# A change to a kernel

A Trainium2 kernel in raw Bass. Each change is traced through the code before it is run; then its result is given, and at the end why.

## The inputs

From the reference program:

~~~python
D_MODEL = 1024
BATCH = 1
SEQ = 512
DEPTH = 2
CONV_DIM = 512
CONV_WIDTH = 3
RET_HEADS = 4
RET_HEAD_DIM = 128
RET_DIM = RET_HEADS * RET_HEAD_DIM
GLA_HEADS = 4
GLA_KEY_HEAD_DIM = 64
GLA_VAL_HEAD_DIM = 128
GLA_KEY_DIM = GLA_HEADS * GLA_KEY_HEAD_DIM
GLA_VAL_DIM = GLA_HEADS * GLA_VAL_HEAD_DIM
GLA_GATE_RANK = 16
GLA_GATE_TAU = 16.0
N_BRANCHES = 3
CHUNK = 64
D_FF = (((8 * D_MODEL + 2) // 3 + 255) // 256) * 256
ROPE_BASE = 10000.0
EPS = 1e-6
IN_COLS = 3 * CONV_DIM + 4 * RET_DIM + 2 * GLA_KEY_DIM + 2 * GLA_VAL_DIM + GLA_GATE_RANK + N_BRANCHES * D_MODEL
DEPTH_2 = 1
HEAD_DIM = 64
D_MIX = D_MODEL
N_HEADS_A = (D_MIX // 2) // HEAD_DIM
N_KV_A = 2
N_HEADS_B = (D_MIX // 2) // HEAD_DIM
DILATED_CONFIGS = ((128, 1), (512, 4), (2048, 16))
Q_BLOCK = 128
GRID_W = 64
ROPE_THETA = 10000.0
D_FF_2 = 2816
NEG_INF = -1e30
A_Q = N_HEADS_A * HEAD_DIM
A_KV = N_KV_A * HEAD_DIM
B_QKV = N_HEADS_B * HEAD_DIM
QKV_COLS = A_Q + 2 * A_KV + 3 * B_QKV
def setup_inputs(seed=0):
    out = dict(first_inputs(seed))
    for name, value in second_inputs(seed + 1).items():
        if name != "x":
            out[name + "_2"] = value
    return out
def setup_inputs(seed=0):
    import zlib
    import numpy as np
    out = dict(_drawn_inputs(seed))
    spreads = {}
    factors = {'ffn1_pre_g_2': 7.795,
     'ffn1_post_g_2': 8.0,
     'mix_pre_g_2': 4.294,
     'mix_post_g_2': 21.3,
     'q_norm_g_2': 8.0,
     'k_norm_g_2': 8.0,
     'ffn2_pre_g_2': 36.863,
     'ffn2_post_g_2': 51.389}
    for name, (base, spread) in spreads.items():
        noise = np.random.default_rng([zlib.crc32(name.encode()), seed]).standard_normal(out[name].shape)
        drawn = base * np.exp(spread * noise) if base else spread * noise
        out[name] = __import__('jax').numpy.asarray(drawn.astype(out[name].dtype))
    for name, factor in factors.items():
        out[name] = (out[name] * factor).astype(out[name].dtype)
    return out
~~~

## The kernel

This version passes the check below. Parts that the changes do not touch are left out, as marked.

~~~python
import math
from contextlib import ExitStack
import numpy as np
import concourse.bass as bass
from concourse import mybir
F32 = mybir.dt.float32
F32R = mybir.dt.float32r
I32 = mybir.dt.int32
U32 = mybir.dt.uint32
ACT = mybir.ActivationFunctionType
ALU = mybir.AluOpType
AX = mybir.AxisListType
CONSTS = 16 * 4
EXP_LN = "natural_log_exp_and_others"
P = 128
T = 512
TT = T // P
D = 1024
KD = D // P
LAYERS = 2
EPS = 1e-6
CONV, RET, GKEY, GVAL, RANK = 512, 512, 256, 512, 16
HEADS = 4
DFF = 2816
FT = DFF // P
HD = 64
NEG = -1e30
LEVELS = (1, 128, 64, 32, 16, 8, 4, 2, 256, 512)
MASKED = LEVELS[1:8]
HALF = P // 2
Q_IN = 6
Q_S = 4
TH = T // 2
LAG = 2
# ... lines 35 to 41 stand in the diff
AHEAD = RING - 1
N_HEAD = 40
# ... lines 44 to 52 left out
N_QKV = 18
# ... lines 54 to 61 left out
P_CONV, P_RETGN, P_GLAGN, P_BA, P_WGA = 32, 44, 48, 52, 54
N_PAR = P_WGA + KD * RANK
H_FIRST, H_F1POST, H_MPRE, H_MPOST, H_F2PRE, H_F2POST, H_QN, H_KN = 0, 8, 16, 24, 32, 40, 48, 49
# ... lines 65 to 72 stand in the diff
    def n(self, p):
        return self.quads * 4 + (self.s + p)
# ... lines 75 to 82 left out
class Outs:
    def __init__(self, quads, s=0):
        self.quads, self.s = quads, s
    def bank(self, e):
        return (self.s + e) % 4
    def uses(self, e):
        return self.quads + (self.s + e) // 4
# ... lines 90 to 92 left out
    def __init__(self, sem, per, credit=0):
        self.sem, self.per, self.credit = sem, per, credit
    def upto(self, inst, n):
        return inst * self.per + (self.credit + n)
class Use:
    def __init__(self, mem, drained, filled, n):
# ... lines 99 to 105 stand in the diff
        if h >= 1:
            layer += [(f"out{3 + h}", 7)]
        if h >= 2:
            layer += [(f"var{2 + h}", 6)]
    layer += [("out7", 7), ("var6", 6), ("var7", 6), ("post0a", 7), ("post0b", 7), ("pre1", 7), ("post1a", 7), ("post1b", 7)]
# ... lines 111 to 115 left out
    for key, b in layer:
        table[key] = (b, used[b])
# ... lines 118 to 120 left out
    for key, b in second:
        table[key] = (b, used[b])
        used[b] += 1
    return table, per
def build(nc, dram):
    ctx = ExitStack()
    with ctx:
        top = [(nc.sbuf_base + 127) // 128 * 128]
        def place(name, shape, dt=F32, offset=None):
            size = 4 * math.prod(shape[1:])
            if offset is None:
                offset = top[0]
                top[0] += (size + 31) // 32 * 32
                assert top[0] <= nc.sbuf_usable_end, name
            return nc.alloc_sbuf_tensor_at(name, shape, dt, offset=offset)
        x = place("x", [P, KD, T])
        u_hi_at = top[0]
        u_hi = place("u_hi", [P, KD, T], F32R)
        u_lo = place("u_lo", [P, KD, T], F32R)
        raw = place("raw", [P, RAW, BLK])
        w_hi = place("w_hi", [P, RING, BLK], F32R)
        w_lo = place("w_lo", [P, RING, BLK], F32R)
        sq_consts = place("sq_consts", [P, N_SQ, P])
        gla_masks = place("gla_masks", [P, len(MASKED), HALF])
        ret_cos = place("ret_cos", [P, T])
        ret_sin = place("ret_sin", [P, T])
        r = place("r", [P, T])
        r_tm = place("r_tm", [P, TT])
        acc = place("acc", [P, T])
        par_all = place("par_all", [P, LAYERS, N_PAR])
        par = place("par", [P, N_PAR])
        par2 = place("par2", [P, N_PAR2])
        inv_freq = place("inv_freq", [P, 1])
        wa2_all = place("wa2_all", [2 * RANK, LAYERS, GKEY])
        wa2 = place("wa2", [2 * RANK, GKEY])
        v_sum = place("v_sum", [P, TT, HEADS])
# ... lines 157 to 163 stand in the diff
        KB = 1024
        place("arena", [P, 88 * KB // 4])
        def region(name, shape, kb, dt=F32):
            assert kb * KB + 4 * math.prod(shape[1:]) <= 88 * KB, name
            return place(name, shape, dt, arena + int(kb * KB))
        sq_x = region("sq_x", [P, KD, T], 0)
        mix_out = region("mix_out", [P, KD, T], 0)
        ffn_out = place("ffn_out", [P, KD, T], F32, u_hi_at)
# ... lines 172 to 174 left out
        s_diag = region("s_diag", [P, HEADS, T], 16)
        s_off = region("s_off", [P, HEADS, 768], 24)
        g_v = region("g_v", [P, TT, GVAL], 36)
        ga_t = region("ga_t", [2 * RANK, T], 44)
        hn_r = region("hn_r", [P, 2, T], 44)
        g_cum = region("g_cum", [P, 2, T], 48)
# ... lines 181 to 188 stand in the diff
        c_b = region("c_b", [P, T], 79)
        z_b = region("z_b", [P, 2, T], 81)
        rot_in = region("rot_in", [P, 2, T], 48)
        rot_s = region("rot_s", [P, 2, T], 52)
        y_b = region("y_b", [P, HEADS, T], 48)
        y_c = region("y_c", [P, HEADS, T], 56)
        r_q = region("r_q", [P, HEADS, T], 64)
        r_k = region("r_k", [P, HEADS, T], 72)
        r_v = region("r_v", [P, TT, RET], 80)
        ret_mask = region("ret_mask", [P, HEADS, T], 36)
# ... lines 199 to 209 left out
        a_v = region("a_v", [P, TT, P], 10)
        a_lo = region("a_lo", [P, 5, T], 0, F32R)
        a_hi = [region("a_q_hi", [P, 4, T], 36, F32R)[:, j, :] for j in range(4)] + [place("a_k_hi", [P, T], F32R, scratch_at)[:, :]]
# ... lines 213 to 234 left out
        ps = [ctx.enter_context(nc.psum_tensor(f"bank{b}", [P, T], F32)) for b in range(8)]
# ... lines 236 to 250 left out
        drained = [sem(f"drained{b}") for b in range(8)]
        filled = [sem(f"filled{b}") for b in range(8)]
        def ev(name, per, credit=0):
            return Event(sem(name), per, credit)
# ... lines 255 to 259 left out
        r_done = ev("r_done", 3)
# ... lines 261 to 266 left out
        zeroed = ev("zeroed", 4)
        ga_split = ev("ga_split", 2)
        z_abs = ev("z_abs", 2)
        z_exp = ev("z_exp", 2)
# ... lines 271 to 280 stand in the diff
        y_hi = ev("y_hi", 12)
        y_lo = ev("y_lo", 12)
# ... lines 283 to 312 left out
        def side(key, li=None):
            b, n = side_table[key]
            return Use(ps[b], drained[b], filled[b], n if li is None else li * side_per[b] + n)
# ... lines 316 to 330 left out
        def pe_block(pe, bl, p, ou, e, in_hi, in_lo, k0=0, kn=KD, first=True, last=True, each_k=None):
# ... lines 332 to 335 left out
            for k in range(kn):
# ... lines 337 to 339 left out
                mm = three(ps[b][:, :], w_hi[:, s, w], w_lo[:, s, w], in_hi[:, k0 + k, :], in_lo[:, k0 + k, :],
# ... lines 341 to 369 left out
        def pe_sums_pre(pe, key, s, li=None):
# ... lines 371 to 374 left out
        def pe_sums_half(pe, key, s, hf, paired, li=None):
# ... lines 376 to 388 left out
            def add(i, hf, ks):
                cols, b = token_half(hf), bl.slot(i)
                if hf == 0 and K_ORDER[0] in ks:
                    pe.wait_ge(lo_split, bl.n(i) + (RAW + 1))
                    pe.wait_ge(drained[ou.bank(i)], ou.uses(i) + 1)
                for k in ks:
                    pe.wait_ge(u_lo_ev.sem, u_lo_ev.upto(s, hf * KD + K_ORDER.index(k) + 1))
                    w = slice(k * P, (k + 1) * P)
                    mm = three(ps[ou.bank(i)][:, cols], w_hi[:, b, w], w_lo[:, b, w], u_hi[:, k, cols], u_lo[:, k, cols],
                               k == K_ORDER[0], k == K_ORDER[-1])
                    if hf == 1 and k == K_ORDER[-1]:
                        mm.then_inc(block_done, 1)
# ... lines 401 to 411 left out
        def pe_down_end(pe, bl, p, ou, e, key, s, li=None):
# ... lines 413 to 433 left out
        def pe_project_end(pe, bl, p, ou, e, in_hi, in_lo, key, s, li=None):
# ... lines 435 to 451 left out
        def pe_sums_tm(pe, key, li=None):
# ... lines 453 to 480 left out
        def act_rsqrt(act, key, li=None, half=False):
# ... lines 482 to 488 left out
        def act_rsqrt_half(act, key, hf, li=None, half=False):
# ... lines 490 to 533 left out
        def act_rsqrt_tm(act, key, li=None):
# ... lines 535 to 629 left out
        def pe_ffn(pe, s, f, bl, ou, pre, post, li=None, more=True):
# ... lines 631 to 654 left out
        def act_ffn(act, s, f, bl, ou, pre, post, li=None, half=False, next_gains=None):
# ... lines 656 to 680 left out
        def dve_ffn(dve, s, f, bl, ou, post_gains, next_gains=None):
            def up(j):
                b, o = turn(bl, ou, j, N_UP, N_UP)
                for i in range(2):
                    if not isinstance(j, int) or i > 0:
                        dve_split(dve, b, 2 * i + AHEAD)
                    else:
                        dve_split(dve, b, 1 + AHEAD)
                        dve.wait_ge(r_done.sem, r_done.upto(s, 1))
# ... lines 690 to 698 left out
                    dve.wait_ge(drained[o.bank(2 * i + 1)], o.uses(2 * i + 1) + 2)
# ... lines 700 to 707 left out
            for m in range(KD - 1):
                for q in range(3):
                    dve_split(dve, b1, 3 * m + q + AHEAD)
# ... lines 711 to 725 stand in the diff
            return slice(HD * (h % 2), HD * (h % 2) + HD)
        def tok(i, n=1):
            return slice(i * P, (i + n) * P)
# ... lines 729 to 749 left out
        def _(sp):
# ... lines 751 to 753 left out
            def load(bl, p, col, size):
                if isinstance(col, int):
                    src = dram["weights"][:, col:col + size]
                else:
                    src = dram["weights"][:, bass.ds(sp.snap(col), size)]
                sp.wait_ge(lo_split, bl.n(p) + 1)
                sp.dma_start(raw[:, bl.raw(p), 0:size], src).then_inc(raw_in[bl.raw(p)], 16)
            def ffn(bl, col):
# ... lines 762 to 765 left out
                with sp.Fori(0, DOWN_TURNS) as j:
                    at = 0
# ... lines 768 to 771 left out
            with sp.Fori(0, LAYERS) as li:
                bl, col = Blocks(li * (N_LAYER // 4)), li * COLS_LAYER
                for i in range(N_HEAD):
                    load(bl, i, col + i * BLK, BLK)
                    if i == RV + 3:
                        src = side("out3", li)
                        sp.wait_ge(src.drained, src.n + 2)
                        sp.dma_start(ret_mask[:, :, :], dram["ret_mask"]).then_inc(masks_in, 16)
                with sp.Fori(0, GATE_TURNS) as j:
                    at = N_HEAD * BLK
                    for i in range(N_GATE):
                        size = BLK if i % 2 == 0 else BLK // 2
# ... lines 784 to 793 left out
            for i in range(N_QKV + KD):
                load(bl, i, col + i * BLK, BLK)
                if i == RING:
                    sp.wait_ge(r_done.sem, r_done.upto(4, 3))
# ... lines 798 to 802 left out
            for i in range(2 * KD):
                k, cols = K_ORDER[i % KD], token_half(i // KD)
                sp.wait_ge(x_ready.sem, x_ready.upto(7, i + 1))
                sp.dma_start(dram["out"][:, k, cols], x[:, k, cols]).then_inc(stored, 16)
            sp.wait_ge(stored, 16 * 2 * KD)
        @block.gpsimd
        def _(pool):
            credits = [(lo_split, RAW), (block_done, RING)] + [(d, 1) for d in drained]
            for i, (free, n) in enumerate(credits):
                nc.gpsimd.memset(wait_cell[:, i:i + 1], 0.0).then_inc(free, n)
            nc.gpsimd.memset(warm_r[:, :].bitcast(F32), 0.0).then_inc(warm_set, 1)
            for i in range(X_PARTS):
                pool.wait_ge(x_in[i], 16)
                c = len(credits) + i
                last = KD if i == X_PARTS - 1 else 0
# ... lines 818 to 832 stand in the diff
                    pool.wait_ge(rot_c.sem, rot_c.upto(li, i + 1))
                    nc.gpsimd.tensor_tensor(to, to, rot_s[:, i % 2, :], ALU.add).then_inc(rot_y.sem, 1)
# ... lines 835 to 881 stand in the diff
                pe.wait_ge(use.drained, use.n + 1)
                nc.tensor.matmul(use.mem[:, :], r_k[:, h, tok(0)], r_q[:, h, :], start=True, stop=True).then_inc(use.filled, 1)
                use = side(f"s{h}1", li)
                pe.wait_ge(use.drained, use.n + 1)
                nc.tensor.matmul(use.mem[:, 0:384], r_k[:, h, tok(1)], r_q[:, h, tok(1, 3)], start=True, stop=True)
                nc.tensor.matmul(use.mem[:, 384:512], r_k[:, h, tok(3)], r_q[:, h, tok(3)], start=True, stop=True).then_inc(use.filled, 1)
                use = side(f"s{h}2", li)
                pe.wait_ge(use.drained, use.n + 1)
                nc.tensor.matmul(use.mem[:, 0:256], r_k[:, h, tok(2)], r_q[:, h, tok(2, 2)], start=True, stop=True).then_inc(use.filled, 1)
            def ret_out(h, li):
                for i in range(3):
                    src = side(f"s{h}{i}", li)
                    pe.wait_ge(src.drained, src.n + 2)
# ... lines 895 to 899 left out
                for kt, a, b in ((0, 0, 512), (1, 512, 896), (2, 896, 1152), (3, 1152, 1280)):
                    mm = nc.tensor.matmul(use.mem[:, tok(kt, TT - kt)], r_v[:, kt, tok(h)], s[:, a:b], start=kt == 0, stop=kt == 3)
                mm.then_inc(use.filled, 1)
# ... lines 903 to 907 left out
            def layer(li):
# ... lines 909 to 920 left out
                for k in range(KD):
                    nc.tensor.matmul(use.mem[:, :], ga_w[:, k, :], u_hi[:, k, :], start=k == 0, stop=False)
                    mm = nc.tensor.matmul(use.mem[:, :], ga_w[:, k, :], u_lo[:, k, :], start=False, stop=k == KD - 1)
                mm.then_inc(use.filled, 1)
                pe_values(pe, bl, GV, ou, GV)
                src = side("ga", li)
                pe.wait_ge(src.drained, src.n + 2)
                pe.wait_ge(par_done.sem, par_done.upto(li, 2))
                for t in range(2):
# ... lines 930 to 944 stand in the diff
                        gla_out(i - 1, li)
# ... lines 946 to 948 left out
                for h in range(HEADS):
# ... lines 950 to 962 left out
                with pe.Fori(0, GATE_TURNS) as j:
                    b, o = turn(bl.on(N_HEAD), ou.on(N_HEAD), j, N_GATE, N_GATE)
                    for i in range(N_GATE // 2):
                        pe_block(pe, b, 2 * i, o, 2 * i, u_hi, u_lo)
                        pe.wait_ge(y_lo.sem, y_lo.upto(li, 12 if i % 3 == 2 else 8))
# ... lines 968 to 1034 left out
            def turn_probs(u):
# ... lines 1036 to 1038 left out
                for j in range(TT):
                    mm = nc.tensor.transpose(use.mem[:, tok(j)], prob[:, u % 4, tok(j)], ident_c)
                mm.then_inc(use.filled, 1)
            def weigh(p):
# ... lines 1043 to 1048 left out
                for h in range(2):
                    src = side(f"pt{2 * p + h}")
# ... lines 1051 to 1054 left out
                for j in range(TT):
                    for h in range(2):
                        v, c = (a_v, HD * h) if dense else (d_v, HD * (2 * t + h))
                        mm = nc.tensor.matmul(use.mem[head_rows(h), tok(it)], v[:, j, c:c + HD], prob_t[:, (2 * p + h) % 4, tok(j)],
# ... lines 1059 to 1079 left out
        def _(act):
            def head_copy(n, li):
# ... lines 1082 to 1086 left out
                nc.scalar.activation(y, use.mem[:, :], ACT.Copy).then_inc(use.drained, 1)
                src = side(f"out{n}", li)
                act.wait_ge(src.drained, src.n + 2)
                nc.scalar.activation(sq_h[n % 2][:, :], y, ACT.Square).then_inc(hn_sq.sem, 1)
            def head_rsqrt(n, li):
# ... lines 1092 to 1094 left out
                    act.wait_ge(hn_y.sem, hn_y.upto(li, n - 1))
                nc.scalar.activation(hn_r[:, n % 2, :], use.mem[:, :], ACT.Ln, scale=1.0 / P, bias=EPS).then_inc(use.drained, 1)
# ... lines 1097 to 1112 stand in the diff
                    act.wait_ge(block_done, bl.n(p + 3) + (RING + 1))
                    nc.scalar.activation(to[:, t, :], use.mem[:, :], ACT.Copy, scale=r_tm[:, t:t + 1]).then_inc(use.drained, 1)
            def gate_silu(g, ou, li):
                act.wait_ge(drained[ou.bank(GR + g)], ou.uses(GR + g) + 2)
                nc.scalar.activation(tgate[g % 2][:, :], tgate[g % 2][:, :], ACT.Silu).then_inc(silu_g.sem, 1)
            def y_high(n, li):
                if n < 4:
                    act.wait_ge(conv_y.sem, conv_y.upto(li, n + 1))
                    to, of = ya_hi, c_a[:, :]
                else:
                    act.wait_ge(y_gated.sem, y_gated.upto(li, n - 3))
                    to, of = (yc_hi, y_c[:, n % 4, :]) if n < 8 else (yb_hi, y_b[:, n % 4, :])
                nc.scalar.activation(to[:, n % 4, :], of, ACT.Copy).then_inc(y_hi.sem, 1)
            def rotate(i, ou, li):
                act.wait_ge(drained[ou.bank(RQ + i)], ou.uses(RQ + i) + 2)
                if i >= 2:
                    act.wait_ge(rot_y.sem, rot_y.upto(li, i - 1))
                for to, of in ((0, HALF), (HALF, 0)):
                    act.dma_start(rot_s[to:to + HALF, i % 2, :], rot_in[of:of + HALF, i % 2, :]).then_inc(rot_moved[i % 2], 16)
            def layer(li):
                bl, ou, s = Blocks(li * (N_LAYER // 4)), layer_outs(li), li * 2
                def split(i):
# ... lines 1135 to 1146 stand in the diff
                values(bl, GV, ou, GV, g_v)
                for t in range(2):
                    act.wait_ge(z_abs.sem, z_abs.upto(li, t + 1))
                    nc.scalar.activation(z_a[t][:, :], z_a[t][:, :], ACT.Exp).then_inc(z_exp.sem, 1)
                for t in range(2):
                    act.wait_ge(z_exp.sem, z_exp.upto(li, t + 1))
# ... lines 1153 to 1168 stand in the diff
                    if i <= 4:
                        head_copy(i - 1, li)
# ... lines 1171 to 1177 left out
                for h in range(HEADS):
# ... lines 1179 to 1260 left out
            for i in range(18):
# ... lines 1262 to 1269 left out
                if i == 5:
# ... lines 1271 to 1273 left out
                    for t in range(TT):
                        last = nc.scalar.activation(a_v[:, t, :], use.mem[:, tok(t)], ACT.Copy, scale=r_tm[:, t:t + 1])
# ... lines 1276 to 1278 left out
                if 2 <= i < 15:
# ... lines 1280 to 1287 left out
                    for q in range(4):
                        to, of = 32 * q, 32 * (q ^ 1)
# ... lines 1290 to 1293 left out
            for p in range(33):
                for h in range(2):
                    u = 2 * p + h
                    if p < 32:
                        e = N_QKV + u
                        act.wait_ge(maxed.sem, maxed.upto(0, u + 1))
                        if u >= 4:
                            old = side(f"pt{u - 4}")
                            act.wait_ge(old.filled, old.n + 1)
                            act.wait_ge(inv_done.sem, inv_done.upto(0, p - 1))
                        b = ou.bank(e)
                        nc.scalar.activation(prob[:, u % 4, :], ps[b][:, :], ACT.Exp, bias=row_max[:, u % 4:u % 4 + 1],
                                             scale=1.0 if p < 16 else -1.0, accum_out=row_sum[:, u % 4:u % 4 + 1]).then_inc(drained[b], 1)
                if p >= 1:
                    for h in range(2):
                        v = 2 * (p - 1) + h
                        if turned_by_act(v):
# ... lines 1311 to 1314 left out
                            nc.scalar.activation(prob_t[:, v % 4, :], use.mem[:, :], ACT.Copy).then_inc(use.drained, 1)
                if p >= 5 and p % 4 == 1 or p == 32:
# ... lines 1317 to 1319 left out
                    nc.scalar.activation(u_hi[:, g, :], use.mem[:, :], ACT.Copy).then_inc(hd_hi.sem, 1)
            for m in range(KD - 2):
                act_split(act, bl, N_QKV + m + AHEAD)
                act_out(act, 5, m, bl, N_QKV + m, ou, N_QKV + 64 + m)
            act_join_mix(act, 5, bl, N_QKV, ou, N_QKV + 64, "post3", None, par2[:, H_F2PRE:H_F2PRE + KD])
# ... lines 1325 to 1373 stand in the diff
                nc.vector.tensor_tensor(lo[:, n % 4, :], of, hi[:, n % 4, :].bitcast(F32), ALU.subtract).then_inc(y_lo.sem, 1)
            def conv(i, bl, ou, li):
                c, part = i // 3, i % 3
# ... lines 1377 to 1403 stand in the diff
            def head_norm(n, li):
                y = (y_c if n < 4 else y_b)[:, n % 4, :]
                gain = (P_GLAGN if n < 4 else P_RETGN) + n % 4
                dve.wait_ge(hn_rr.sem, hn_rr.upto(li, n + 1))
                nc.vector.scalar_tensor_tensor(y, y, par[:, gain:gain + 1], hn_r[:, n % 2, :], ALU.mult, ALU.mult).then_inc(hn_y.sem, 1)
# ... lines 1409 to 1419 left out
            def ret_decay(h, li):
                s, mask = s_ret[:, h % 2, :], ret_mask[:, h, :]
                if h == 0:
                    dve.wait_ge(masks_in, li * 16 + 16)
                if h >= 2:
                    old = side(f"out{2 + h}", li)
                    dve.wait_ge(old.filled, old.n + 1)
# ... lines 1427 to 1436 left out
            def layer(li):
# ... lines 1438 to 1446 left out
                for i in range(4):
                    if i > 1:
                        split(i)
                    if i == 0:
                        split(1)
                        dve.wait_ge(r_done.sem, r_done.upto(s, 1))
                    use = result(ou, i)
                    dve.wait_ge(block_done, bl.n(i) + (RING + 1))
                    if i < 2:
                        nc.vector.scalar_tensor_tensor(g_q[:, i, :], use.mem[:, :], HD ** -0.5, r[:, :], ALU.mult, ALU.mult).then_inc(use.drained, 1)
                    else:
                        nc.vector.tensor_tensor(g_k[:, i - 2, :], use.mem[:, :], r[:, :], ALU.mult).then_inc(use.drained, 1)
# ... lines 1459 to 1464 left out
                for t in range(2):
                    use = side(f"z{t}", li)
                    dve.wait_ge(use.filled, use.n + 1)
                    nc.vector.tensor_scalar(z_b[:, t, :], use.mem[:, :], par[:, P_BA + t:P_BA + t + 1], None, ALU.add).then_inc(use.drained, 1)
                for t in range(2):
                    src = side(f"z{t}", li)
# ... lines 1471 to 1477 stand in the diff
                for t in range(2):
# ... lines 1479 to 1496 stand in the diff
                        y_low(3, li)
                    if i >= 2:
# ... lines 1499 to 1514 left out
                for t in range(TT):
                    dve.wait_ge(drained[ou.bank(RV + t)], ou.uses(RV + t) + 2)
                    nc.vector.tensor_reduce(v_sum[:, t, :], r_v[:, t, :].rearrange("p (h n) -> p h n", h=HEADS),
                                            AX.X, ALU.add).then_inc(rv_sum.sem, 1)
                for t in range(TT):
# ... lines 1520 to 1730 left out
    for li in range(LAYERS):
# ... lines 1732 to 1760 left out
    for li in range(LAYERS):
        cols = [per_partition(a["norm_mix_pre"][li + 1] if li + 1 < LAYERS else a["ffn1_pre_g_2"][0])]
# ... lines 1763 to 1766 left out
        out.append(np.concatenate(cols, axis=1))
    return np.stack(out, axis=1)
def second_gains(a):
    cols = [per_partition(a["norm_mix_pre"][0])]
    cols += [per_partition(a[n + "_2"][0]) for n in ("ffn1_post_g", "mix_pre_g", "mix_post_g", "ffn2_pre_g", "ffn2_post_g")]
    cols += [np.concatenate([a[n + "_2"][0][AXIAL]] * 2).reshape(P, 1) for n in ("q_norm_g", "k_norm_g")]
    return np.concatenate(cols, axis=1)
# ... lines 1774 to 1778 left out
    for lev in MASKED:
        mask = (i // lev == j // lev) & (j % lev < lev // 2)
# ... lines 1781 to 1802 left out
def kernel(**inputs):
# ... lines 1804 to 1817 left out
    dram = {k: nc.dram_tensor(f"in_{k}", v.shape, mybir.dt.from_np(v.dtype), kind="ExternalInput").ap() for k, v in arrays.items()}
    dram["out"] = nc.dram_tensor("out", (P, KD, T), F32, kind="ExternalOutput").ap()
# ... lines 1820 to 1823 left out
~~~

## The check

Each version is built for the chip and then run in the instruction-level simulator with its race detector on. The run must end, and the outputs must be finite and agree with the reference within bounds. A version can fail by a data race, a semaphore race, a deadlock, NaN or inf, wrong values, a read of memory that it has not written, or a refusal by the build. The simulator fills memory that was never written with NaN and refuses most reads of bytes that still belong to an earlier tile.

## Change 1, to the kernel above

~~~diff
--- before.py
+++ after.py
@@ -35,7 +35,8 @@
 K_ORDER = (6, 7, 0, 1, 2, 3, 4, 5)
 LATE_BANK = 5
 X_PARTS = 4
-UNITS = [(lev, t) for lev in LEVELS for t in range(2)]
+LAST = len(LEVELS) - 1
+CONV_LEVELS = {0: 1, 1: 2, 2: 3, 3: 4, 5: 5, 6: 6, 8: 7, 9: 8, 10: LAST}
 BLK = 1024
 RING = 4
 RAW = 2
@@ -65,8 +66,8 @@
 N_PAR2 = 50
 C_ONES, C_IDENT, C_BD64 = range(3)
 N_SQ = 3
-def level_keys(u):
-    return [f"gla{u}{i}" for i in range(2 if UNITS[u][0] in (1, 512) else 1)]
+def level_keys(n):
+    return [f"gla{n}{i}" for i in range(HEADS if n in (0, LAST) else 2)]
 class Blocks:
     def __init__(self, quads, s=0):
         self.quads, self.s = quads, s
@@ -99,7 +100,7 @@
         self.mem, self.drained, self.filled, self.n = mem, drained, filled, n
 def side_banks():
     layer = [("pre0", 7), ("tm0", 6), ("ga", 4), ("z0", 5), ("z1", 6)]
-    layer += [(key, 4 + i % 4) for i, key in enumerate(k for u in range(len(UNITS)) for k in level_keys(u))]
+    layer += [(key, 4 + i % 4) for i, key in enumerate(k for n in range(len(LEVELS)) for k in level_keys(n))]
     layer += [("out0", 7), ("out1", 7), ("out2", 7), ("var0", 6), ("out3", 7), ("var1", 6), ("var2", 6), ("var3", 6)]
     for h in range(HEADS):
         layer += [(f"s{h}0", 4), (f"s{h}1", 5), (f"s{h}2", 6)]
@@ -157,7 +158,7 @@
         row_max = place("row_max", [P, 4])
         row_sum = place("row_sum", [P, 4])
         row_inv = place("row_inv", [P, 4])
-        wait_cell = place("wait_cell", [P, 2 * len(UNITS)])
+        wait_cell = place("wait_cell", [P, 40])
         scratch_at = top[0]
         S = [place(f"scratch{i}", [P, T]) for i in range(5)]
         arena = top[0]
@@ -181,8 +182,9 @@
         g_q = region("g_q", [P, 2, T], 52)
         g_k = region("g_k", [P, 2, T], 56)
         lev_e = region("lev_e", [P, 2, T], 60)
-        lev_q = region("lev_q", [P, 2, T], 64)
-        lev_k = region("lev_k", [P, 2, T], 68)
+        lev_q = [region("lev_q0", [P, 2, T], 64), region("lev_q1", [P, 2, T], 44)]
+        lev_k = [region("lev_k0", [P, 2, T], 68), region("lev_k1", [P, 2, T], 81)]
+        r_r = region("r_r", [P, T], 86)
         c_t = region("c_t", [P, T], 72)
         c_z = region("c_z", [P, T + 2], 74)
         c_a = region("c_a", [P, T], 77)
@@ -271,10 +273,10 @@
         z_ln = ev("z_ln", 2)
         z_log = ev("z_log", 2)
         cum_done = ev("cum_done", 2)
-        n_lev = len(UNITS) - 2
-        lev_d = ev("lev_d", n_lev)
-        lev_x = ev("lev_x", n_lev)
-        lev_qk = ev("lev_qk", n_lev)
+        lev_d = ev("lev_d", LAST)
+        lev_x = ev("lev_x", LAST)
+        lev_qk = ev("lev_qk", LAST)
+        r_squared = ev("r_squared", 1)
         conv_t = ev("conv_t", 4)
         conv_a = ev("conv_a", 12)
         conv_y = ev("conv_y", 4)
@@ -711,15 +713,18 @@
                 dve_out(dve, s, m, o1, m, post_gains, ffn_out)
             dve_join_ffn(dve, s, f, b1, o1, post_gains, ffn_out, next_gains)
         GQ, GK, GV, CV, RQ, RK, RV, GR, RG = 0, 2, 4, 8, 20, 24, 28, 32, 36
-        unit_no = {u: i for i, u in enumerate(UNITS)}
-        def conv_units(i):
-            return [2 + 2 * (i - 3), 3 + 2 * (i - 3)] if 3 <= i <= 11 else []
+        def both(ap):
+            return ap[:, :, :].rearrange("p t n -> p (t n)")
+        def by_rows(h):
+            return h % 2 * 2 + h // 2
+        def conv_level(i):
+            return CONV_LEVELS.get(i, 0)
         def halves(ap, lev):
             v = ap.rearrange("p (n b) -> p n b", b=lev)
             return v[:, :, 0:lev // 2], v[:, :, lev // 2:lev]
         def middles(ap, lev):
             v, h = ap.rearrange("p (n b) -> p n b", b=lev), lev // 2
-            return v[:, :, h - 1:h].to_broadcast([P, T // lev, h])
+            return v[:, :, h - 1:h].to_broadcast([P, 2 * T // lev, h])
         def by_head(ap):
             return ap[:, 0:T].rearrange("p (h n) -> p h n", h=2)
         def head_rows(h):
@@ -818,15 +823,15 @@
                 nc.gpsimd.memset(wait_cell[:, c:c + 1], 0.0).then_inc(x_ready.sem, KD // X_PARTS + last)
             with pool.Fori(0, LAYERS) as li:
                 nc.gpsimd.memset(ga_w[:, :, :].bitcast(F32), 0.0).then_inc(zeroed.sem, 1)
-                nc.gpsimd.memset(lev_q[:, :, :], 0.0).then_inc(zeroed.sem, 1)
-                nc.gpsimd.memset(lev_k[:, :, :], 0.0).then_inc(zeroed.sem, 1)
+                nc.gpsimd.memset(lev_k[0][:, :, :], 0.0).then_inc(zeroed.sem, 1)
                 nc.gpsimd.memset(c_z[:, 0:2], 0.0).then_inc(zeroed.sem, 1)
                 ou = layer_outs(li)
                 for i in range(8):
                     to = (r_q if i < 4 else r_k)[:, i % 4, :]
                     if i == 0:
-                        old = side(f"gla{len(UNITS) - 1}1", li)
-                        pool.wait_ge(old.filled, old.n + 1)
+                        for h in (2, 3):
+                            old = side(f"gla{LAST}{h}", li)
+                            pool.wait_ge(old.filled, old.n + 1)
                     pool.wait_ge(drained[ou.bank(RQ + i)], ou.uses(RQ + i) + 2)
                     nc.gpsimd.tensor_tensor(to, rot_in[:, i % 2, :], ret_cos[:, :], ALU.mult).then_inc(rot_c.sem, 1)
                     pool.wait_ge(rot_z.sem, rot_z.upto(li, i + 1))
@@ -835,47 +840,65 @@
                 pool.wait_ge(x_ready.sem, x_ready.upto(li * 2 + 2, 2 * KD))
         @block.tensor
         def _(pe):
-            def unit(u, li):
-                lev, t = UNITS[u]
-                if lev == 1:
+            def level(n, li):
+                if n == 0:
                     for e in range(4):
                         pe.wait_ge(drained[layer_outs(li).bank(GQ + e)], layer_outs(li).uses(GQ + e) + 2)
-                    q, k = g_q[:, t, :], g_k[:, t, :]
                 else:
-                    pe.wait_ge(lev_qk.sem, lev_qk.upto(li, u - 1))
-                    q, k = lev_q[:, u % 2, :], lev_k[:, u % 2, :]
-                for i, key in enumerate(level_keys(u)):
-                    use = side(key, li)
-                    pe.wait_ge(use.drained, use.n + 1)
-                    if lev == 1:
+                    pe.wait_ge(lev_qk.sem, lev_qk.upto(li, n))
+                q, k = lev_q[(n - 1) % 2], lev_k[(n - 1) % 2]
+                use = [side(key, li) for key in level_keys(n)]
+                if n == 0:
+                    for t in range(2):
+                        for h in range(2):
+                            pe.wait_ge(use[2 * t + h].drained, use[2 * t + h].n + 1)
                         for kt in range(TT):
-                            mm = nc.tensor.matmul(use.mem[:, tok(kt)], k[head_rows(i), tok(kt)], q[head_rows(i), tok(kt)],
-                                                  start=True, stop=True)
-                    else:
-                        tiles = [i] if lev == 512 else [0, 2] if lev == 256 else range(TT)
-                        n = T // 2 // len(tiles)
-                        for c, kt in enumerate(tiles):
-                            cols = slice(c * n, (c + 1) * n)
-                            mm = nc.tensor.matmul(by_head(use.mem)[:, :, cols], k[:, tok(kt)], by_head(q)[:, :, cols],
-                                                  start=True, stop=True)
-                    mm.then_inc(use.filled, 1)
+                            for h in range(2):
+                                mm = nc.tensor.matmul(use[2 * t + h].mem[:, tok(kt)], g_k[head_rows(h), t, tok(kt)],
+                                                      g_q[head_rows(h), t, tok(kt)], start=True, stop=True)
+                                if kt == TT - 1:
+                                    mm.then_inc(use[2 * t + h].filled, 1)
+                    return
+                if n == LAST:
+                    for t in range(2):
+                        for h in range(2):
+                            pe.wait_ge(use[2 * t + h].drained, use[2 * t + h].n + 1)
+                        for kt in range(2):
+                            for h in range(2):
+                                mm = nc.tensor.matmul(use[2 * t + h].mem[:, kt * TH:kt * TH + TH], k[head_rows(h), t, tok(kt)],
+                                                      q[head_rows(h), t, 0:TH], start=True, stop=True)
+                                if kt == 1:
+                                    mm.then_inc(use[2 * t + h].filled, 1)
+                    return
+                tiles = [0, 2] if LEVELS[n] == 256 else range(TT)
+                size = T // 2 // len(tiles)
+                for bank in use:
+                    pe.wait_ge(bank.drained, bank.n + 1)
+                for t in range(2):
+                    for c, kt in enumerate(tiles):
+                        for h in range(2):
+                            at = t * TH + c * size
+                            mm = nc.tensor.matmul(use[h].mem[:, at:at + size], k[head_rows(h), t, tok(kt)],
+                                                  q[head_rows(h), t, c * size:(c + 1) * size], start=True, stop=True)
+                            if t == 1 and c == len(tiles) - 1:
+                                mm.then_inc(use[h].filled, 1)
             def gla_out(h, li):
                 if h % 2 == 0:
                     for t in range(TT):
                         pe.wait_ge(drained[layer_outs(li).bank(GV + t)], layer_outs(li).uses(GV + t) + 2)
                     for hh in range(2):
-                        src = side(f"gla{unit_no[(512, h // 2)]}{hh}", li)
+                        src = side(f"gla{LAST}{h + hh}", li)
                         pe.wait_ge(src.drained, src.n + 2)
                 use = side(f"out{h}", li)
                 pe.wait_ge(use.drained, use.n + 1)
                 def add(kt, qt, n, s, first=False, last=False):
                     return nc.tensor.matmul(use.mem[:, tok(qt, n)], g_v[:, kt, tok(h)], s, start=first, stop=last)
                 for i in range(TT):
-                    add(i, i, 1, s_diag[:, h, tok(i)], i == 0)
-                add(0, 1, 1, s_off[:, h, 0:128])
-                add(2, 3, 1, s_off[:, h, 128:256])
-                add(0, 2, 2, s_off[:, h, 256:512])
-                add(1, 2, 2, s_off[:, h, 512:768], last=True).then_inc(use.filled, 1)
+                    add(i, i, 1, s_diag[:, by_rows(h), tok(i)], i == 0)
+                add(0, 1, 1, s_off[:, by_rows(h), 0:128])
+                add(2, 3, 1, s_off[:, by_rows(h), 128:256])
+                add(0, 2, 2, s_off[:, by_rows(h), 256:512])
+                add(1, 2, 2, s_off[:, by_rows(h), 512:768], last=True).then_inc(use.filled, 1)
             def ret_scores(h, li):
                 pe.wait_ge(rot_y.sem, rot_y.upto(li, 4 + h + 1))
                 use = side(f"s{h}0", li)
@@ -930,15 +953,12 @@
                     use = side(f"z{t}", li)
                     pe.wait_ge(use.drained, use.n + 1)
                     nc.tensor.matmul(use.mem[:, :], wa2[:, tok(t)], ga_t[:, :], start=True, stop=True).then_inc(use.filled, 1)
-                unit(0, li)
-                unit(1, li)
+                level(0, li)
                 for i in range(12):
                     project(CV + i)
-                    for u in conv_units(i - 1):
-                        unit(u, li)
+                    if conv_level(i - 1):
+                        level(conv_level(i - 1), li)
                 project(RQ)
-                for u in conv_units(11):
-                    unit(u, li)
                 for i in range(1, 8):
                     project(RQ + i)
                     if i <= 4:
@@ -1097,16 +1117,23 @@
                 src = side(f"var{n}", li)
                 act.wait_ge(src.drained, src.n + 2)
                 nc.scalar.activation(hn_r[:, n % 2, :], hn_r[:, n % 2, :], ACT.Exp, scale=-0.5).then_inc(hn_rr.sem, 1)
-            def level_exp(u, li):
-                act.wait_ge(lev_d.sem, lev_d.upto(li, u - 1))
-                nc.scalar.activation(lev_e[:, u % 2, :], lev_e[:, u % 2, :], ACT.Exp, scale=1.0 / 16).then_inc(lev_x.sem, 1)
-            def take_off(u, li):
-                lev, t = UNITS[u]
-                for i, key in enumerate(level_keys(u)):
+            def level_exp(n, li):
+                act.wait_ge(lev_d.sem, lev_d.upto(li, n))
+                nc.scalar.activation(both(lev_e), both(lev_e), ACT.Exp, scale=1.0 / 16).then_inc(lev_x.sem, 1)
+            def take_off(n, li):
+                for i, key in enumerate(level_keys(n)):
                     use = side(key, li)
                     act.wait_ge(use.filled, use.n + 1)
-                    a = 0 if lev == 256 else 256 * (i + 1)
-                    nc.scalar.activation(s_off[:, 2 * t:2 * t + 2, a:a + T // 2], by_head(use.mem), ACT.Copy).then_inc(use.drained, 1)
+                    if n == LAST:
+                        nc.scalar.activation(s_off[:, by_rows(i), TH:3 * TH], use.mem[:, :], ACT.Copy).then_inc(use.drained, 1)
+                    else:
+                        nc.scalar.activation(s_off[:, 2 * i:2 * i + 2, 0:TH], by_head(use.mem), ACT.Copy).then_inc(use.drained, 1)
+            def first_tap(i, ou, li):
+                c = i // 3
+                act.wait_ge(drained[ou.bank(CV + i)], ou.uses(CV + i) + 2)
+                if c > 0:
+                    act.wait_ge(y_lo.sem, y_lo.upto(li, c))
+                nc.scalar.activation(c_a[:, :], c_z[:, 0:T], ACT.Copy, scale=par[:, P_CONV + c:P_CONV + c + 1]).then_inc(conv_a.sem, 1)
             def values(bl, p, ou, e, to):
                 for t in range(TT):
                     use = result(ou, e + t)
@@ -1135,12 +1162,14 @@
                     act_split(act, bl, i + AHEAD)
                 nc.scalar.preload_act_table_set(EXP_LN)
                 act.wait_ge(par_done.sem, par_done.upto(li, 2))
-                act.wait_ge(zeroed.sem, zeroed.upto(li, 4))
+                act.wait_ge(zeroed.sem, zeroed.upto(li, 3))
                 nc.scalar.activation(ga_w[:, :, 0:RANK], par[:, P_WGA:].rearrange("p (k n) -> p k n", k=KD),
                                      ACT.Copy).then_inc(ga_split.sem, 1)
                 split(1)
                 act_rsqrt(act, "pre0", li)
                 act_rsqrt_tm(act, "tm0", li)
+                act.wait_ge(r_done.sem, r_done.upto(s, 1))
+                nc.scalar.activation(r_r[:, :], r[:, :], ACT.Square).then_inc(r_squared.sem, 1)
                 for i in range(2, 8):
                     split(i)
                 act.wait_ge(r_tm_done.sem, r_tm_done.upto(li, 1))
@@ -1153,16 +1182,17 @@
                     nc.scalar.activation(z_a[t][:, :], z_a[t][:, :], ACT.Ln, bias=1.0).then_inc(z_ln.sem, 1)
                 for i in range(12):
                     split(CV + i)
-                    for u in conv_units(i):
-                        level_exp(u, li)
-                    if i == 11:
-                        take_off(16, li)
-                        take_off(17, li)
+                    if conv_level(i):
+                        level_exp(conv_level(i), li)
+                    if i == 0:
+                        nc.scalar.activation(both(lev_k[1]), both(lev_k[0]), ACT.Copy).then_inc(zeroed.sem, 1)
+                    if i % 3 == 1:
+                        first_tap(i, ou, li)
+                    if i > 0 and conv_level(i - 1) >= LAST - 1:
+                        take_off(conv_level(i - 1), li)
                     if i % 3 == 2:
                         y_high(i // 3, li)
                 split(RQ)
-                take_off(18, li)
-                take_off(19, li)
                 for i in range(1, 8):
                     split(RQ + i)
                     rotate(i - 1, ou, li)
@@ -1325,49 +1355,48 @@
             act_ffn(act, 6, 3, bl.on(N_QKV + KD), ou.on(N_QKV + 64 + KD), "pre4", "post4", half=True)
         @block.vector
         def _(dve):
-            def exponents(u, li):
-                lev, t = UNITS[u]
-                cl, cr = halves(g_cum[:, t, :], lev)
-                mid = middles(g_cum[:, t, :], lev)
-                el, er = halves(lev_e[:, u % 2, :], lev)
-                if t == 0:
+            def exponents(n, li):
+                lev = LEVELS[n]
+                cl, cr = halves(both(g_cum), lev)
+                mid = middles(both(g_cum), lev)
+                el, er = halves(both(lev_e), lev)
+                if n == 1:
                     dve.wait_ge(cum_done.sem, cum_done.upto(li, 2))
-                if u >= 4:
-                    dve.wait_ge(lev_qk.sem, lev_qk.upto(li, u - 3))
+                else:
+                    dve.wait_ge(lev_qk.sem, lev_qk.upto(li, n - 1))
                 nc.vector.tensor_tensor(er, cr, mid, ALU.subtract)
                 nc.vector.tensor_tensor(el, mid, cl, ALU.subtract).then_inc(lev_d.sem, 1)
-            def decayed(u, li):
-                lev, t = UNITS[u]
-                el, er = halves(lev_e[:, u % 2, :], lev)
-                dve.wait_ge(lev_x.sem, lev_x.upto(li, u - 1))
-                if u >= 4:
-                    for key in level_keys(u - 2):
+            def decayed(n, li):
+                lev, q, k = LEVELS[n], lev_q[(n - 1) % 2], lev_k[(n - 1) % 2]
+                dve.wait_ge(lev_x.sem, lev_x.upto(li, n))
+                if n <= 2:
+                    dve.wait_ge(zeroed.sem, zeroed.upto(li, 3 if n == 1 else 4))
+                if n > 2:
+                    for key in level_keys(n - 2):
                         old = side(key, li)
                         dve.wait_ge(old.filled, old.n + 1)
-                for h in range(2):
-                    to = by_head(lev_q[:, u % 2, :])[head_rows(h), h, :].rearrange("p (n b) -> p n b", b=lev // 2)
-                    nc.vector.tensor_tensor(to, halves(g_q[:, t, :], lev)[1][head_rows(h)], er[head_rows(h)], ALU.mult)
-                nc.vector.tensor_tensor(halves(lev_k[:, u % 2, :], lev)[0], halves(g_k[:, t, :], lev)[0], el, ALU.mult).then_inc(lev_qk.sem, 1)
-            def select(u, li):
-                lev, t = UNITS[u]
-                if lev == 1:
-                    for h, key in enumerate(level_keys(u)):
-                        use = side(key, li)
-                        dve.wait_ge(use.filled, use.n + 1)
-                        tiles = [ap.rearrange("p (a n) -> p a n", a=TT) for ap in (s_diag[:, 2 * t + h, :], use.mem[:, :])]
+                def right(ap):
+                    return ap.rearrange("p t (n b) -> p t n b", b=lev)[:, :, :, lev // 2:]
+                to = q[:, :, 0:TH].rearrange("p t (n b) -> p t n b", b=lev // 2)
+                nc.vector.tensor_tensor(to, right(g_q[:, :, :]), right(lev_e[:, :, :]), ALU.mult)
+                nc.vector.tensor_tensor(halves(both(k), lev)[0], halves(both(g_k), lev)[0],
+                                        halves(both(lev_e), lev)[0], ALU.mult).then_inc(lev_qk.sem, 1)
+            def select(n, li):
+                lev = LEVELS[n]
+                for i, key in enumerate(level_keys(n)):
+                    use = side(key, li)
+                    dve.wait_ge(use.filled, use.n + 1)
+                    if n == 0:
+                        tiles = [ap.rearrange("p (a n) -> p a n", a=TT) for ap in (s_diag[:, by_rows(i), :], use.mem[:, :])]
                         diagonal = ident_c.rearrange("p (o n) -> p o n", o=1).to_broadcast([P, TT, P])
                         nc.vector.tensor_tensor(tiles[0], tiles[1], diagonal, ALU.mult).then_inc(use.drained, 1)
-                elif lev in MASKED:
-                    use = side(f"gla{u}0", li)
-                    dve.wait_ge(use.filled, use.n + 1)
-                    n, b = P // lev, lev // 2
-                    mask = gla_masks[:, MASKED.index(lev), :].rearrange("p (o n b) -> p o n b", o=1, b=b).to_broadcast([P, TT, n, b])
-                    nc.vector.memset(wait_cell[:, u:u + 1], 0.0)
-                    for h in range(2):
-                        to = s_diag[:, 2 * t + h, :].rearrange("p (a n b) -> p a n b", a=TT, b=lev)[:, :, :, b:]
-                        of = by_head(use.mem)[:, h, :].rearrange("p (a n b) -> p a n b", a=TT, b=b)
-                        copy = nc.vector.copy_predicated(to, mask.bitcast(U32), of)
-                    copy.then_inc(use.drained, 1)
+                    else:
+                        b = lev // 2
+                        mask = gla_masks[:, MASKED.index(lev), :].rearrange("p (o n b) -> p o n b", o=1, b=b).to_broadcast([P, 2 * TT, P // lev, b])
+                        nc.vector.memset(wait_cell[:, 2 * n + i:2 * n + i + 1], 0.0)
+                        to = s_diag[:, 2 * i:2 * i + 2, :].rearrange("p h (a n b) -> p (h a) n b", a=TT, b=lev)[:, :, :, b:]
+                        of = use.mem[:, :].rearrange("p (a n b) -> p a n b", a=2 * TT, b=b)
+                        nc.vector.copy_predicated(to, mask.bitcast(U32), of).then_inc(use.drained, 1)
             def y_low(n, li):
                 dve.wait_ge(y_hi.sem, y_hi.upto(li, n + 1))
                 hi, lo, of = ((ya_hi, ya_lo, c_a[:, :]), (yc_hi, yc_lo, y_c[:, n % 4, :]), (yb_hi, yb_lo, y_b[:, n % 4, :]))[n // 4]
@@ -1377,27 +1406,25 @@
                 use = result(ou, CV + i)
                 dve.wait_ge(block_done, bl.n(CV + i) + (RING + 1))
                 if part == 0:
-                    nc.vector.tensor_tensor(c_t[:, :], use.mem[:, :], r[:, :], ALU.mult).then_inc(use.drained, 1)
-                    dve.wait_ge(drained[ou.bank(CV + i)], ou.uses(CV + i) + 2)
-                    nc.vector.tensor_tensor(c_t[:, :], c_t[:, :], r[:, :], ALU.mult).then_inc(conv_t.sem, 1)
+                    if c == 0:
+                        dve.wait_ge(r_squared.sem, r_squared.upto(li, 1))
+                    nc.vector.tensor_tensor(c_t[:, :], use.mem[:, :], r_r[:, :], ALU.mult).then_inc(use.drained, 1)
                 elif part == 1:
-                    dve.wait_ge(conv_t.sem, conv_t.upto(li, c + 1))
+                    dve.wait_ge(drained[ou.bank(CV + i - 1)], ou.uses(CV + i - 1) + 2)
+                    if c == 0:
+                        dve.wait_ge(zeroed.sem, zeroed.upto(li, 3))
                     nc.vector.tensor_tensor(c_z[:, 2:], use.mem[:, :], c_t[:, :], ALU.mult).then_inc(use.drained, 1)
-                    dve.wait_ge(drained[ou.bank(CV + i)], ou.uses(CV + i) + 2)
-                    if c == 0:
-                        dve.wait_ge(zeroed.sem, zeroed.upto(li, 4))
-                    for w in range(3):
-                        gain = par[:, P_CONV + 4 * w + c:P_CONV + 4 * w + c + 1]
-                        if w == 0:
-                            nc.vector.tensor_scalar(c_a[:, :], c_z[:, 0:T], gain, None, ALU.mult).then_inc(conv_a.sem, 1)
-                        else:
-                            dve.wait_ge(conv_a.sem, conv_a.upto(li, 3 * c + w))
-                            nc.vector.scalar_tensor_tensor(c_a[:, :], c_z[:, w:w + T], gain, c_a[:, :], ALU.mult, ALU.add).then_inc(conv_a.sem, 1)
                 else:
                     nc.vector.tensor_tensor(c_b[:, :], use.mem[:, :], r[:, :], ALU.mult).then_inc(use.drained, 1)
                     dve.wait_ge(drained[ou.bank(CV + i)], ou.uses(CV + i) + 2)
                     dve.wait_ge(conv_a.sem, conv_a.upto(li, 3 * c + 3))
                     nc.vector.tensor_tensor(c_a[:, :], c_a[:, :], c_b[:, :], ALU.mult).then_inc(conv_y.sem, 1)
+            def next_taps(i, li):
+                c = i // 3
+                for w in (1, 2):
+                    gain = par[:, P_CONV + 4 * w + c:P_CONV + 4 * w + c + 1]
+                    dve.wait_ge(conv_a.sem, conv_a.upto(li, 3 * c + w))
+                    nc.vector.scalar_tensor_tensor(c_a[:, :], c_z[:, w:w + T], gain, c_a[:, :], ALU.mult, ALU.add).then_inc(conv_a.sem, 1)
             def rotated(i, li):
                 dve.wait_ge(rot_moved[i % 2], li * 128 + (i // 2 * 32 + 32))
                 nc.vector.tensor_tensor(rot_s[:, i % 2, :], rot_s[:, i % 2, :], ret_sin[:, :], ALU.mult).then_inc(rot_z.sem, 1)
@@ -1471,7 +1498,6 @@
                     dve.wait_ge(src.drained, src.n + 2)
                     nc.vector.scalar_tensor_tensor(z_a[t][:, :], z_b[:, t, :], -1.0, z_b[:, t, :], ALU.mult, ALU.min).then_inc(z_abs.sem, 1)
                 select(0, li)
-                select(1, li)
                 for t in range(2):
                     dve.wait_ge(z_ln.sem, z_ln.upto(li, t + 1))
                     nc.vector.scalar_tensor_tensor(z_b[:, t, :], z_b[:, t, :], 0.0, z_a[t][:, :], ALU.min, ALU.subtract).then_inc(z_log.sem, 1)
@@ -1479,18 +1505,20 @@
                     dve.wait_ge(z_log.sem, z_log.upto(li, t + 1))
                     nc.vector.tensor_tensor_scan(g_cum[:, t, :], ones_c[:, 0:1].to_broadcast([P, T]), z_b[:, t, :], 0.0,
                                                  ALU.mult, ALU.add).then_inc(cum_done.sem, 1)
-                dve.wait_ge(zeroed.sem, zeroed.upto(li, 4))
+                exponents(1, li)
                 for i in range(12):
-                    for u in conv_units(i):
-                        exponents(u, li)
                     split(CV + i)
                     if i % 3 == 0 and i > 0:
                         y_low(i // 3 - 1, li)
                     conv(i, bl, ou, li)
-                    for u in conv_units(i):
-                        decayed(u, li)
-                    for u in conv_units(i - 1):
-                        select(u, li)
+                    if conv_level(i):
+                        decayed(conv_level(i), li)
+                    if i % 3 == 1:
+                        next_taps(i, li)
+                    if 0 < conv_level(i) < LAST:
+                        exponents(conv_level(i) + 1, li)
+                    if 0 < conv_level(i - 1) < LAST - 1:
+                        select(conv_level(i - 1), li)
                 for i in range(8):
                     split(RQ + i)
                     if i == 0:
~~~

### Trace

1. Hunks in order.
- `CONV_LEVELS` maps conv step to level: 0→1, 1→2, 2→3, 3→4, 5→5, 6→6, 8→7, 9→8, 10→LAST=9.
- `level_keys`: four keys for levels 0 and 9, two otherwise. `side_banks` deals them over banks 4 to 7. `wait_cell` becomes 40 wide.
- Arena: `lev_q` at 64 and 44 KB, `lev_k` at 68 and 81 KB, and `r_r` at 86 KB.
- Events: `lev_d`, `lev_x` and `lev_qk` have 9 per layer, and `r_squared` 1.
- Helpers `both`, `by_rows`, `conv_level`.
- Pool: zeroes `ga_w`, `lev_k[0]`, `c_z[:, 0:2]` (3 increments) and waits on two last keys.
- PE: `level`, `gla_out` with `by_rows`, and the project loop.
- ACT: `level_exp`, `take_off`, `first_tap`, the `r_r` square, and the copy `lev_k[0]`→`lev_k[1]`.
- DVE: `exponents`, `decayed`, `select`, `conv`, `next_taps`, and the loop.

2. Key counts. New: 4 + 8·2 + 4 = 24. Old: 2·2 + 16 + 2·2 = 24. `wait_cell`: 2·20 = 40 as before, and `2 * n + i` reaches 15. No key moves the later banks.

3. Banks. Level 0 takes 4, 5, 6, 7; level 1 takes 4, 5; level 2 takes 6, 7; level 7 (keys 16, 17) takes 4, 5; level 8 takes 6, 7; level 9 takes 4 to 7. Could two row tiles write one bank at once? In `level`, head h goes to `use[h]` or `use[2 * t + h]`, so rows 0-63 and rows 64-127 always have different banks. That closes the row tile hazard.

4. Overlays. `lev_q[1]` covers 44-48 KB, where `ga_t` lies. `ga_t` is last read by the z matmuls; DVE waits for `use.filled` of z0 and z1 before `decayed(2)`. `hn_r` is written after `out0`, behind level 9 on PE, and level 8 is the last reader of `lev_q[1]`. `lev_k[1]` covers 81-85 KB, exactly `z_b`. Does the ACT copy overwrite `z_b` while the scan reads it? ACT first runs `level_exp(1)`, which waits `lev_d` 1, and that comes from `exponents(1)` after `cum_done` 2. Ordered. `r_r` is 86-88 KB, clear of `z_b`. `r_v` comes later: its ACT writes follow `first_tap(10)`, which waits for the DVE drain of CV+10, issued after the last `r_r` read in `conv(9)`; the drain of CV+9 is awaited at `conv(10)`.

5. Zeroing, layer 0. Pool gives `zeroed` 1, 2, 3. ACT waits `zeroed.upto(li, 3)` before `ga_w`, hence before its copy. At i = 0 ACT runs, in order: `split(CV+0)`; `level_exp(1)`, whose completion gives `lev_x` = 1; then `nc.scalar.activation(both(lev_k[1]), both(lev_k[0]), ACT.Copy).then_inc(zeroed.sem, 1)`, giving 4. The copy reads all 1024 columns of `lev_k[0]`.

6. DVE meanwhile: `exponents(1)`, `split(CV+0)`, `conv(0)`, `decayed(1)`. In `decayed(1)`, `k = lev_k[0]`. Its waits are `lev_x.upto(li, 1)` = 1 and `zeroed.upto(li, 3 if n == 1 else 4)` = 3. Then it writes q, and then `halves(both(k), lev)[0]`, columns 0-63 of every 128 in `lev_k[0]`.

7. Is that write ordered after the ACT read of the same bytes? `lev_x` = 1 is posted by the exp, the instruction in front of the copy. `zeroed` = 3 is posted by Pool alone. The increment posted by the copy is the fourth, which DVE awaits only in `decayed(2)`. The earlier DVE waits at this point include the one in `split(CV+0)`, `r_squared` 1 (posted much earlier on ACT) and `block_done` for the CV+0 result. These can depend on ACT's splits, but every one of those up to CV+0 precedes the copy. `first_tap`, the next ACT instruction with a named increment, is awaited only at i = 1. Nothing printed orders the copy's read before the write, nor the reverse.

8. How close in time? When `decayed(1)` is already waiting on `lev_x`, the copy runs 1024 elements at 0.833 ns plus overhead, about 1.0 µs. DVE spends 512 elements of fp32 `tensor_tensor` at 1× on q, about 0.7 µs by the Trainium skill's VectorE page, and then starts on `lev_k[0]`. The accesses can truly overlap. Layer 1 repeats it with 5, 7 and 8.

9. Would the values be wrong? Level 2 masks out key rows outside its left halves, and unwritten columns only need to be finite. Stale level 1 keys are finite, so the numbers probably survive. The conflict remains a plain unordered read and write.

10. The other changes. `lev_e` is now single. `exponents(n+1)` waits `lev_qk` n, so both readers in `decayed(n)` are done. `decayed(n)` for n > 2 waits `level_keys(n - 2)` filled, which protects the two-slot q and k; level 7 waits for level 5, and so on.

11. Conv. `first_tap(1)` waits the drain of CV+1, posted with the `c_z` write, then gives `conv_a` 1. `next_taps` waits 1, then 2, and `conv(2)` waits 3. `c_a` is reused only after `y_lo` ≥ c. `c_t` is read after the drain of CV+i-1. The next `c_z` write follows `next_taps`, which waited on the ACT read.

12. Progress at the end. PE issues level 8 after CV+10 and level 9 after CV+11. ACT at i = 10 runs `level_exp(9)`, `first_tap(10)`, `take_off(8)`; at i = 11 `take_off(9)`. Level 9 needs banks 4, 5 from `select(7)` at DVE i = 9 and banks 6, 7 from `take_off(8)`. No cycle. `by_rows` gives slots 0, 2, 1, 3 for both keys and heads; `select` with `2 * i` puts head rows i, t at slot 2i + t, which agrees.

13. Weighing. The overlays, banks, conv chain and slot order close. One access does not: ACT's read of `lev_k[0]` against the `decayed(1)` write, in each layer. The printed waits leave it open on every schedule, and a detector run is expected to report it before any output is compared. Wrong values or a hang look unlikely. Forecast: a data race on `lev_k[0]`.

Verdict before the run: it fails with a data race (chance of passing: 10 in 100).

### Result

The version failed with a data race.

~~~text
RaceCondition: Single-core race (core 0)
WRITE(lev_k0_96) without proper synchronization with prior op READ(lev_k0_96) which is Activation instruction #54, but this WRITE is only synchronized with Activation instructions through #53.
Prior Instruction I-8900 : ACT Activation out=[dt.float32@lev_k1_97_set:[[1024, 128], [1, 1024]]] in=[dt.float32@lev_k0_96_set:[[1024, 128], [1, 1024]], 0, 1, 0] func=ActivationFunctionType.Copy  update:S[zeroed]++1
Current Instruction I-11646 : DVE TensorTensor out=[dt.float32@lev_k0_96_set:[[1024, 128], [128, 8], [1, 64]]] in=[dt.float32@g_k_92_set:[[1024, 128], [128, 8], [1, 64]], dt.float32@lev_e_93_set:[[1024, 128], [128, 8], [1, 64]]] op=AluOpType.mult  update:S[lev_qk]++1
~~~

## Trying a fix

Step 7 found this. The message's READ, Activation #54, is the copy `lev_k[0]` to `lev_k[1]`; DVE's I-11646 in `decayed(1)` knows ACT only through #53, matching `level_exp(1)`. DVE must await the copy's own increment, `zeroed` 4, before that write.

~~~diff
--- before.py
+++ after.py
@@ -1370,6 +1370,6 @@
                 lev, q, k = LEVELS[n], lev_q[(n - 1) % 2], lev_k[(n - 1) % 2]
                 dve.wait_ge(lev_x.sem, lev_x.upto(li, n))
-                if n <= 2:
-                    dve.wait_ge(zeroed.sem, zeroed.upto(li, 3 if n == 1 else 4))
+                if n == 1:
+                    dve.wait_ge(zeroed.sem, zeroed.upto(li, 4))
                 if n > 2:
                     for key in level_keys(n - 2):
~~~

The fourth `zeroed` increment is posted by the copy, so DVE's first write to `lev_k[0]` follows its read in both layers; `decayed(2)` follows on the same engine. The copy needs nothing beyond `level_exp(1)`, whose `lev_x` 1 DVE already awaits at this point, so no wait cycle arises. Counts and space stay unchanged. The remaining risk is a fault hidden behind this one, perhaps in the unprinted lines or the overlays. Chance of passing: 87 in 100.

The patched version passed the check.

The run confirms that waiting for the copy's increment ends the race; whether values would have been wrong stays untested, and the patched version was not run on a chip. It cures the fault and gives up the overlap of the copy with the q product of `decayed(1)`, though only the `lev_k[0]` write needs the wait. "DVE must await the copy's own increment" is too strong: with the copy ahead of `level_exp(1)`, after its own `cum_done` wait, `lev_x` would order it.

## Why change 1 failed

The deciding rule is the detector's: a read and a write of the same bytes on two engines fail unless a wait orders them, and a wait covers the producer only through the instruction whose increment it counts. Before the change Pool filled both key slots by memset, no engine read one to fill the other, and DVE awaited all four `zeroed` before its loop.

The engines also run unsynchronized on a chip, so the overlap is real there. By the printed code the result likely survives (not run): stale keys are finite, the copied buffer serves levels 2, 4, 6 and 8, the masks drop keys outside left halves, and level 8 rewrites both key tiles it reads.

The trace in hindsight. The forecast was right, by the real cause; steps 5 to 7 decided it.

Step 8 has one false count: "Layer 1 repeats it with 5, 7 and 8". With 9 `lev_x` per layer, DVE awaits `lev_x` 10 and `zeroed` 7, and the copy posts 8; no 5 takes part there.

Step 7 calls `first_tap` "the next ACT instruction with a named increment". That is false: at i = 1 ACT runs `level_exp(2)`, which posts `lev_x`, before `first_tap(1)`. DVE awaits that increment only in `decayed(2)`, so the conclusion of step 7 stands.

The result settles the doubt of step 7. The patched version keeps the overlays, banks and conv chain of steps 3, 4, 11 and 12, so those closures hold in the simulator, step 4's ordering of the copy onto `z_b` through `level_exp(1)` included. Step 7 leaned on left-out split lines for the remark that earlier splits precede the copy; the message confirms that nothing later was awaited.

To carry over. When a fill of a second buffer becomes a copy from the first, check that the first writer of the source is ordered after the copy: for instance by a wait for the copy's own increment or for one posted by a later compute instruction on the copy's engine, not for one posted by the instruction in front of it.
